# A change to a kernel

A Trainium2 kernel in raw Bass. Each change is traced through the code before it is run; then its result is given, and at the end why.

## The inputs

From the reference program:

~~~python
D_MODEL = 1024
BATCH = 1
SEQ = 1024
DEPTH = 1
DEC_BATCH = 8
DEC_SEQ = 8
PAST_LEN = 4096
PAGE_SIZE = 128
N_META = 16
BLOCK = 128
META_PAD = BLOCK - N_META
A_HEADS = 4
A_DK = 128
A_DV = 128
A_KW = A_HEADS * A_DK
A_VW = A_HEADS * A_DV
A_CONV = 4
A_CONV_CH = 2 * A_KW + A_VW
A_CHUNK = 64
B_HEADS = 8
B_KV_HEADS = 2
B_GROUP = B_HEADS // B_KV_HEADS
B_HD = 64
WINDOW = 128
C_CH = 512
C_CONV = 31
N_BRANCH = 3
BRANCH_W = 512
N_GROUPS = 4
EXP_PER_GROUP = 4
N_EXPERTS = N_GROUPS * EXP_PER_GROUP
TOP_K_IN_GROUP = 2
D_EXPERT = 256
EPS = 1e-6
SPLIT_SIZES = (A_KW, A_KW, A_VW, A_VW, A_HEADS, A_HEADS,
               B_HEADS * B_HD, B_KV_HEADS * B_HD, B_KV_HEADS * B_HD,
               2 * C_CH, N_BRANCH * D_MODEL)
IN_W = sum(SPLIT_SIZES)
kernel_name = 'hybrid_gdn_swa_conformer_hmoe_step'
~~~

## The kernel

This version passes the check below. Parts that the changes do not touch are left out, as marked.

~~~python
import numpy as np
# ... lines 2 to 7 stand in the diff
P = 128
D = 1024
KD = D // P
SEQ, NS, TS, NM = 1024, 8, 8, 16
S = NS * TS
TOK = S + SEQ
ALL = TOK + NM
NT = 1 + SEQ // P
H, DK = 4, 128
CONV, QKV = 4, 3 * H * DK
HB, KVH, HD = 8, 2, 64
W = 128
CC, CT = 512, 31
NG, EPG, E, F = 4, 4, 16, 256
# ... lines 22 to 28 left out
CH = 368
CHS = [(0, CH), (CH, CH), (2 * CH, CH)]
CHP = [(0, CH), (CH, CH), (2 * CH, TOK - 2 * CH)]
EXS, EXP_ = NS * (CONV - 1 + TS), CONV - 1 + NM + SEQ
# ... lines 33 to 35 left out
CI = 0
CU = CI + P
CN = CU + 2 * P
CS = CN + 2 * P
CSS = CS + 2 * P
CL = CSS + 2 * P
CQ = CL + 7 * P
C1 = CQ + NS + 1
# ... lines 44 to 50 stand in the diff
    c = np.zeros((P, NCST), np.float32)
    c[:, CI:CU] = np.eye(P)
    for n, seq in enumerate((seq0, np.zeros(P, int))):
        same = seq[:, None] == seq[None, :]
        upto = same & (i[:, None] <= i[None, :])
        c[:, CU + n * P:CU + (n + 1) * P] = upto
# ... lines 57 to 62 left out
    c[:, CQ:C1] = seq0[:, None] == np.arange(NS + 1)[None, :]
    c[:, C1:CB] = 1.0
    d = i[:, None] + P - np.arange(2 * P)[None, :]
    c[:, CB:CM] = np.where((d >= 0) & (d < W), 0, NEG)
    t = (i % TS)[:, None]
    j = np.arange(W + NM + TS)[None, :]
# ... lines 69 to 75 stand in the diff
        self.sem, self.names, self.next = sem, names.split(), 0
    def __call__(self, name):
        assert self.names[self.next % len(self.names)] == name, (name, self.names, self.next)
        self.next += 1
        return self.sem, 1
    def at(self, n, name):
        return self.sem, n * len(self.names) + (self.names.index(name) + 1)
def wait(e, value):
    sem, v = value
    if not isinstance(v, int) or v > 0:
# ... lines 86 to 103 stand in the diff
    def sem(name):
# ... lines 105 to 111 stand in the diff
    qw = small("qw", 1)
    eps = small("eps", 2)
    sink = small("sink", HB)
    sinkr = small("sinkr", 1)
    alog = small("alog", H)
    dtb = small("dtb", H)
# ... lines 118 to 125 left out
    R1 = up(cursor[0])
    R2 = R1 + KD * ALL
    R3 = R2 + 12 * ALL
    R4, R5, R6 = R3 + 4 * TOK, R3 + 8 * TOK, R3 + 12 * TOK
    RW = R3 + 16 * TOK
    hT = place("hT", R1, KD, ALL)
# ... lines 132 to 145 left out
    at = place("at", R3 + 4 * D, NAT)
# ... lines 147 to 192 left out
    gs = place("gs", RW + 6 * KD * P, 2, CH)
    gm = place("gm", RW + 6 * KD * P + 2 * CH, 2, CH)
    wo = place("wo", RW, KD, D)
    x2 = place("x2", R3, NT, D)
    wr = place("wr", RW + 8 * D, KD, NG + E)
    mst = place("mst", R2 + KD * TOK, KD, P)
# ... lines 199 to 205 stand in the diff
    esel = place("esel", RC + 144, NT, EPG)
    ra = place("ra", RC + 184, NT, E)
    rb = place("rb", RC + 328, NT, EPG)
    rc = place("rc", RC + 368, NT, EPG)
    rd = place("rd", RC + 408, NT, EPG)
# ... lines 211 to 220 stand in the diff
    w_in = A["w_in"][0]
    s_small, s_wat, s_out = sem("small_loaded"), sem("wat_loaded"), sem("outputs_written")
    s_hist, s_x, s_x0 = sem("hist_loaded"), sem("x_loaded"), sem("x0_loaded")
    s_w = [sem(f"w_slot{k}_loaded") for k in range(4)]
# ... lines 225 to 232 stand in the diff
    st = {}
    def steps(key, pe="", act="", dve="", pool=""):
        st[key] = tuple(Steps(sem(f"{key}_{n}"), s) if s else None
                        for n, s in (("pe", pe), ("act", act), ("dve", dve), ("pool", pool)))
    steps("pre", pe="hist", act="histT chistT", dve="vec")
    steps("A1", pe="tr proj", act="sq std", dve="rs h hTt", pool="hT")
# ... lines 239 to 244 left out
    steps("rows", pe="q u", act="q", dve="u")
    steps("l2", pe="ss", act="sq std", dve="norm")
    steps("at", pe="sc trm tra trb pv oT", act="exp PTa oT", dve="sc max den PTm PTb o", pool="q")
    steps("sa", pe="kT sc tr pv oT", act="kT exp PT", dve="qs sc max den o oT")
    steps("gd", pe="G kkpq kv At D1 " + " ".join(f"W{l} X{l}" for l in range(1, 7)) + " u v2 o dS",
          act="eG dec D1 " + " ".join(f"W{l}" for l in range(1, 7)) + " nw o",
          dve="cols arg At PT2 kq A D1 " + "B1 B2 X1 B3 X2 B4 X3 B5 X4 B6 X5 X6" + " vn S",
# ... lines 252 to 261 stand in the diff
        e.drain().then_inc(s_end, 1)
        e.wait_ge(s_end, 4 * k)
    def tile_cols(t):
        return bass.ds(S + P * (t - 1), P) if not isinstance(t, int) else slice(S + P * (t - 1), S + P * t)
    def ds(start, n):
        return slice(start, start + n) if isinstance(start, int) else bass.ds(start, n)
    def b3(ap, n):
        return ap.unsqueeze(2).to_broadcast([ap.shape[0], ap.shape[1], n])
    def b2(ap, n):
        return ap.unsqueeze(1).to_broadcast([ap.shape[0], n, ap.shape[1]])
    block = nc.Block()
    block.__enter__()
    @block.sync
    def _(sp):
        def load(dst, src, s):
            sp.dma_start(dst, src).then_inc(s, 16)
        def store(dst, src):
# ... lines 279 to 285 stand in the diff
        load(nrow[KD + 1:KD + 2, HD:P], A["swa_q_norm_w"], s_small)
        load(n2w[:], A["norm2_w"][0].rearrange("(p k) -> p k", k=KD), s_small)
        load(sink[:], A["swa_sinks"][0].partition_broadcast(P), s_small)
        load(alog[:], A["gdn_a_log"][0].partition_broadcast(P), s_small)
        load(dtb[:], A["gdn_dt_bias"][0].partition_broadcast(P), s_small)
        load(kw[:], A["swa_k_norm_w"][0].partition_broadcast(P), s_small)
# ... lines 292 to 294 left out
        sp.wait_ge(s_init, 1)
# ... lines 296 to 310 left out
        with sp.Fori(1, NT) as t:
            sp.wait_ge(*st["A1"][2].at(t - 1, "h"))
# ... lines 313 to 315 left out
        sp.wait_ge(*st["pre"][1].at(0, "chistT"))
        for k in range(4):
            load_w(ds(P * k, P), k)
        with sp.Fori(1, 3) as i:
            for k in range(4):
                sp.wait_ge(*st["bq"][0].at(i * 4 + k - 4, "proj"))
                load_w(ds(i * 4 * P + k * P, P), k)
        for k in range(4):
            sp.wait_ge(*st["bq"][0].at(8 + k, "proj"))
            load_w(ds(C_Z + P * k, P), k)
        for j in range(4):
            for g in range(2):
                k = 2 * (j % 2) + g
                sp.wait_ge(*(st["bz"][0].at(k, "proj") if j < 2 else
                             st["bu"][0].at(j - 2, ("gate", "value")[g])))
                load_w(ds(C_U + CC * (1 - g) + P * j, P), k)
        sp.wait_ge(*st["rows"][2].at(0, "u"))
        sp.wait_ge(*st["rows"][1].at(0, "q"))
# ... lines 334 to 338 left out
        sp.wait_ge(s_out, st_out["n"])
        sp.sem_inc(s_hq, 1)
        sp.wait_ge(s_end, 4)
# ... lines 342 to 346 left out
        sp.wait_ge(s_end, 8)
        load(vm[:], kv[S:S + NM, 0, P:2 * P], s_vm)
        sp.wait_ge(s_end, 12)
# ... lines 350 to 355 left out
        sp.wait_ge(s_end, 16)
        load(S0[:], A["state_gdn"][0].rearrange("b h k v -> k b h v"), s_S0)
        sp.wait_ge(*st["gd"][2].at(0, "S"))
        store(O["state_gdn_s"][0].rearrange("b h k v -> k b h v"), S0[:])
        sp.wait_ge(*st["gd"][2].at(NT - 1, "S"))
        store(O["state_gdn_p"][0, 0].rearrange("h k v -> k h v"), St[:])
        sp.wait_ge(s_out, st_out["n"])
        sp.sem_inc(s_sT, 1)
# ... lines 364 to 368 left out
                load(bw[:, k, r], A["w_branch"][0, r][:, ds(P * n, P)].rearrange("(k p) n -> p k n", p=P), s_gw[k])
        sp.wait_ge(s_end, 24)
        load_m(0, 0)
        load_m(1, 1)
        with sp.Fori(1, 4) as i:
# ... lines 374 to 402 stand in the diff
        def mm(out, lhsT, rhs, start=True, stop=True):
            return pe.matmul(out, lhsT, rhs, start=start, stop=stop, skip_group_check=True)
        def tr(out, in_):
            n = in_.shape[0]
            return pe.transpose(out, in_, cst[0:n, CI:CI + n])
        pe.wait_ge(s_small, 16 * N_SMALL)
# ... lines 409 to 416 left out
        tr(ps[:, 4, 0:KD + 2], nrow[:]).then_inc(*st["pre"][0]("hist"))
        PA1, AA1, DA1, LA1 = st["A1"]
        PA2, AA2, DA2, _ = st["A2"]
        def a1(t):
# ... lines 421 to 426 left out
            m.then_inc(*PA1("tr"))
# ... lines 428 to 437 left out
        def a2(t):
# ... lines 439 to 443 left out
            tr(ps[:, 5, 0:P], at[:, 520:648]).then_inc(*PA2("qkT"))
# ... lines 445 to 458 left out
        def bq(n, k):
            pe.wait_ge(s_w[k], 16 * (n // 4) + 16 if isinstance(n, int) else n * 4 + 16 - 4 * k)
# ... lines 461 to 467 left out
        PZ, AZ, _, _ = st["bz"]
        for k in range(4):
            pe.wait_ge(s_w[k], 64)
            proj(k, k % 2, CHP, AB.at(10 + k, "ev") if k < 2 else AZ.at(k - 2, "z")).then_inc(*PZ("proj"))
# ... lines 472 to 478 left out
        PL, AL, DL, _ = st["ln"]
        pe.wait_ge(*DU.at(3, "conv"))
        for c, (c0, n) in enumerate(CHP):
            if c:
                pe.wait_ge(*AL.at(c - 1, "std"))
# ... lines 484 to 486 left out
            pe.wait_ge(*AL.at(c, "sq"))
# ... lines 488 to 490 left out
        PR, AR, DR, _ = st["rows"]
# ... lines 492 to 498 left out
        pe.wait_ge(*AL.at(2, "std"))
# ... lines 500 to 502 left out
        P2, A2, D2, _ = st["l2"]
        def l2(n):
            pe.wait_ge(*A2.at(n, "sq"))
# ... lines 506 to 515 left out
        def attend(t, n):
            first = isinstance(n, int)
# ... lines 518 to 563 left out
        PS, AS, DS, _ = st["sa"]
# ... lines 565 to 570 left out
        for b in range(NS):
            for g in range(KVH):
                r = slice(HD * g, HD * (g + 1))
                m0 = 32 * (2 * (b % 2) + g)
                c0 = (W + NM + TS) * (b // 2 % 3)
# ... lines 576 to 603 left out
        def delta(t):
            first = isinstance(t, int)
# ... lines 606 to 623 left out
            for l in range(1, 7):
# ... lines 625 to 631 left out
                heads(lambda h: mm(bank(7, h), G["Dm"][:, h], G["Wt"][:, h])).then_inc(*PG(f"X{l}"))
# ... lines 633 to 680 left out
        PN, AN, DN, _ = st["gn"]
        with pe.Fori(0, H) as h:
            pe.wait_ge(*AN.at(h, "sq"))
# ... lines 684 to 686 left out
            pe.wait_ge(*AN.at(h, "std"))
        end_phase(pe, 6)
        PM, AM, DM, _ = st["mg"]
# ... lines 690 to 711 left out
        PO, AO, DO, LO = st["op"]
        pe.wait_ge(s_wo, 48)
        def outproj(t):
            first = isinstance(t, int)
            rows = S if first else P
            pe.wait_ge(*LO.at(t, "stage"))
# ... lines 718 to 720 left out
            m.then_inc(*PO("mix"))
            pe.wait_ge(*DO.at(t, "h"))
            for k in range(KD):
                m = tr(ps[:, 2 + k // 4, P * (k % 4):P * (k % 4) + rows], he[0:rows, k:D:KD])
            m.then_inc(*PO("tr"))
            pe.wait_ge(*DO.at(t, "hT"))
            for k in range(KD):
                m = mm(ps[0:rows, 4, 0:NG + E], h2t[:, k, 0:rows], wr[:, k], k == 0, k == KD - 1)
            m.then_inc(*PO("rt"))
# ... lines 730 to 770 stand in the diff
            return act.activation(out, in_, fn, **kw)
        e1, e128 = eps[:, 0:1], eps[:, 1:2]
        act.wait_ge(*st["pre"][0].at(0, "hist"))
        f(histT[:].rearrange("p c n -> p (c n)"), ps[:, 0, 0:12 * NHR], ACT.Copy).then_inc(*st["pre"][1]("histT"))
        f(chistT[:, 0:2].rearrange("p c n -> p (c n)"), ps[:, 1, 0:480], ACT.Copy)
        f(chistT[:, 2:4].rearrange("p c n -> p (c n)"), ps[:, 2, 0:480], ACT.Copy).then_inc(*st["pre"][1]("chistT"))
        PA1, AA1, DA1, _ = st["A1"]
        PA2, AA2, DA2, _ = st["A2"]
        act.wait_ge(s_init, 2)
        def a1(t):
            if isinstance(t, int):
                act.wait_ge(s_x0, 32)
            else:
                act.wait_ge(s_x, t * 16)
                act.wait_ge(*DA1.at(t - 1, "rs"))
            f(sqj[:], xt[:], ACT.Square, accum_out=st1[:, 0:1]).then_inc(*AA1("sq"))
            act.drain()
            f(st1[:, 1:2], st1[:, 0:1], ACT.Sqrt, scale=1.0 / D, bias=e1).then_inc(*AA1("std"))
        def a2(t):
# ... lines 790 to 794 left out
            f(at[:, NAT // 2:NAT], ps[:, 3, 0:NAT // 2], ACT.Copy).then_inc(*AA2("at"))
            act.drain()
            f(sq2[:], at[:, 8:8 + NQK], ACT.Square).then_inc(*AA2("sq2"))
# ... lines 798 to 801 left out
            f(kT[:, ds(P * t, P)], ps[:, 5, 0:P], ACT.Copy).then_inc(*AA2("qT"))
# ... lines 803 to 807 left out
        _, AGB, DGB, _ = st["gb"]
# ... lines 809 to 818 left out
        def bq(n, k):
# ... lines 820 to 830 left out
            f(exP(p)[:, CONV - 1:o], ps[:, q + 2, CH - NM:CH], ACT.Copy).then_inc(*AB("ev"))
        def silu(n):
            act.wait_ge(*DB.at(n, "conv"))
            f(qkv[:, ds(n, 1), :], qkv[:, ds(n, 1), :], ACT.Silu).then_inc(*AB("silu"))
# ... lines 835 to 841 left out
        PZ, AZ, _, _ = st["bz"]
# ... lines 843 to 855 left out
        PL, AL, DL, _ = st["ln"]
        for c, (c0, n) in enumerate(CHP):
            act.wait_ge(*DL.at(c, "cent"))
            f(sqb[:, :, 0:n], oc[:, :, c0:c0 + n], ACT.Square).then_inc(*AL("sq"))
            act.wait_ge(*PL.at(c, "var"))
            f(rsb[:, 0, 0:n], ps[:, 7, 0:n], ACT.Sqrt, scale=1.0 / CC, bias=e1).then_inc(*AL("std"))
# ... lines 862 to 866 left out
        PR, AR, DR, _ = st["rows"]
        act.wait_ge(*PR.at(0, "q"))
        f(hq[:, 0, :], ps[0:24, 0:3, :].rearrange("p b n -> p (b n)"), ACT.Copy)
        f(hq[0:3, 1, :], ps[0:3, 3:6, :].rearrange("p b n -> p (b n)"), ACT.Copy).then_inc(*AR("q"))
        P2, A2, D2, _ = st["l2"]
# ... lines 872 to 889 left out
        def attend(t, n):
# ... lines 891 to 895 left out
            f(PT[:, 0:4].rearrange("p h n -> p (h n)"), ps[:, 0:2, :].rearrange("p b n -> p (b n)"),
              ACT.Copy).then_inc(*AT_("PTa"))
# ... lines 898 to 906 left out
        PS, AS, DS, _ = st["sa"]
# ... lines 908 to 910 left out
        f(kTw[:, :, W + NM:], kT[:, 0:S].rearrange("p (b n) -> p b n", b=NS), ACT.Copy).then_inc(*AS("kT"))
# ... lines 912 to 915 left out
        act.wait_ge(*PS.at(0, "tr"))
        f(PTw[:].rearrange("p q n -> p (q n)"), ps[:, 0, :], ACT.Copy)
        f(PTn[:].rearrange("p q n -> p (q n)"), ps[0:NM + TS, 1, :], ACT.Copy).then_inc(*AS("PT"))
# ... lines 919 to 922 left out
        def delta(t):
            first = isinstance(t, int)
# ... lines 925 to 928 left out
            act.wait_ge(*DG.at(t, "cols"))
# ... lines 930 to 934 left out
            f(flat(G["Dt"][:]), ps[:, 6, :], ACT.Copy).then_inc(*AG("D1"))
            for l in range(1, 7):
                act.wait_ge(*PG.at(t, f"W{l}"))
                f(flat(G["Wt"][:]), ps[:, 5, :], ACT.Copy).then_inc(*AG(f"W{l}"))
            act.wait_ge(*PG.at(t, "u"))
            f(flat(G["nwT"][:]), ps[:, 4, :], ACT.Copy, scale=-1.0).then_inc(*AG("nw"))
# ... lines 941 to 947 left out
            cols = slice(0, n) if first else bass.ds(S + NM + P * (t - 1), P)
# ... lines 949 to 954 left out
        PN, AN, DN, _ = st["gn"]
        def gnorm(h):
            f(gnt[:], qkv[:, ds(h, 1), :].rearrange("p a n -> p (a n)"), ACT.Square).then_inc(*AN("sq"))
# ... lines 958 to 962 left out
            m.then_inc(*AN("std"))
# ... lines 964 to 967 left out
        PM, AM, DM, _ = st["mg"]
# ... lines 969 to 979 left out
        merge(0)
        with act.Fori(1, KD) as n:
            merge(n)
        end_phase(act, 7)
        PO, AO, DO, _ = st["op"]
# ... lines 985 to 991 stand in the diff
        outproj(0)
        with act.Fori(1, NT) as t:
            outproj(t)
        _, AR_, DR_, _ = st["rt"]
        act.wait_ge(*DR_.at(0, "gm"))
        f(ra[:, :, 0:NG], ra[:, :, 0:NG], ACT.Exp).then_inc(*AR_("eg"))
# ... lines 998 to 1017 stand in the diff
            return ve.tensor_tensor(out, a, b, op)
        def ts(out, a, s1, op0, s2=None, op1=ALU.bypass):
            return ve.tensor_scalar(out, a, s1, s2, op0, op1)
        def stt(out, a, s, b, op0, op1):
            return ve.scalar_tensor_tensor(out=out, in0=a, scalar=s, in1=b, op0=op0, op1=op1)
# ... lines 1023 to 1035 left out
        PA2, AA2, DA2, _ = st["A2"]
        def a1(t):
            ve.wait_ge(*AA1.at(t, "std"))
            ve.reciprocal(st1[:, 2:3], st1[:, 1:2]).then_inc(*DA1("rs"))
            ve.drain()
            ts(ht[:], xt[:], st1[:, 2:3], ALU.mult).then_inc(*DA1("h"))
            ve.wait_ge(*PA1.at(t, "tr"))
            if not isinstance(t, int):
                ve.wait_ge(*PA1.at(t - 1, "proj"))
                ve.wait_ge(*LA1.at(t - 1, "hT"))
# ... lines 1046 to 1049 left out
        def a2(t):
# ... lines 1051 to 1058 left out
            rs = st2[:, 20:28].rearrange("p (g j) -> p g j", g=2).unsqueeze(3).to_broadcast([P, 2, 4, HD])
# ... lines 1060 to 1064 left out
            tt(kk, kk, b2(kw[:], KVH), ALU.mult).then_inc(*DA2("qk"))
# ... lines 1066 to 1073 left out
        _, AGB, DGB, _ = st["gb"]
# ... lines 1075 to 1080 left out
        ts(tmp36[:], tmp36[:], 0.0, ALU.max).then_inc(*DGB("m"))
# ... lines 1082 to 1086 left out
        stt(ab[:, :, 0:H], tmp36[:], -1.0, b2(alog[:], NT), ALU.mult, ALU.mult).then_inc(*DGB("g"))
        end_phase(ve, 1)
        PB, AB, DB, LB = st["bq"]
        def bq(n, k):
# ... lines 1091 to 1093 left out
            es = ext[:, p, 0:EXS].rearrange("p (b n) -> p b n", b=NS)
# ... lines 1095 to 1143 left out
        PL, AL, DL, _ = st["ln"]
        for c, (c0, n) in enumerate(CHP):
# ... lines 1146 to 1155 left out
        PR, AR, DR, _ = st["rows"]
        ve.wait_ge(*PR.at(0, "u"))
        ve.tensor_copy(hu[:], ps[0:S + CT - 1, 6, :]).then_inc(*DR("u"))
        P2, A2, D2, _ = st["l2"]
# ... lines 1160 to 1206 left out
        PS, AS, DS, _ = st["sa"]
# ... lines 1208 to 1211 left out
        for r in range(4):
            rows, g, n = slice(32 * r, 32 * r + 32), r % 2, W + NM + TS
# ... lines 1214 to 1248 left out
        def delta(t):
            first = isinstance(t, int)
# ... lines 1251 to 1253 left out
            ve.tensor_copy(gsm[:, 0:8], ps[:, 7, 0:8]).then_inc(*DG("cols"))
# ... lines 1255 to 1264 left out
            tt(G["AtT"][:], G["AtT"][:], b2(cc(CS + v * P), H), ALU.mult).then_inc(*DG("At"))
# ... lines 1266 to 1274 left out
            tt(G["Am"][:], hb(5), b3(beta, P), ALU.mult).then_inc(*DG("A"))
# ... lines 1276 to 1278 left out
            tt(G["Dm"][:], b2(ident, H), G["B0"][:], ALU.subtract).then_inc(*DG("D1"))
            tt(G["B1"][:], G["Am"][:], b2(cc(CL + P), H), ALU.mult).then_inc(*DG("B1"))
            for l in range(1, 7):
# ... lines 1282 to 1286 left out
                ve.wait_ge(*PG.at(t, f"X{l}"))
                if l < 6:
                    tt(flat(G["Dm"][:]), flat(G["Dm"][:]), ps[:, 6, :], ALU.subtract)
                tt(flat(G["Dt"][:]), flat(G["Dt"][:]), ps[:, 7, :], ALU.subtract).then_inc(*DG(f"X{l}"))
# ... lines 1291 to 1321 left out
        PN, AN, DN, _ = st["gn"]
        ve.wait_ge(s_sT, 1)
        with ve.Fori(0, H) as h:
            ve.wait_ge(*AN.at(h, "std"))
# ... lines 1326 to 1332 left out
            stt(o[:, S:], raw[:, S + NM:], nvec[:, KD:KD + 1], gstd[:, S:], ALU.mult, ALU.mult).then_inc(*DN("b"))
        end_phase(ve, 6)
        PM, AM, DM, _ = st["mg"]
        with ve.Fori(0, KD) as n:
            for c, (c0, w) in enumerate(CHP):
                q = 3 * n + c
                o = mT[:, ds(n, 1), c0:c0 + w].rearrange("p a n -> p (a n)")
                for r in range(3):
# ... lines 1341 to 1346 left out
                    tt(gm[:, r % 2, 0:w], ps[:, 2 * r + 1, 0:w], gs[:, r % 2, 0:w], ALU.mult).then_inc(*DM(f"m{r}"))
# ... lines 1348 to 1351 left out
        PO, AO, DO, LO = st["op"]
# ... lines 1353 to 1356 left out
        def outproj(t):
            first = isinstance(t, int)
            rows = S if first else P
            x = x2[0:rows, ds(t, 1), :].rearrange("p a n -> p (a n)")
            ve.wait_ge(*PO.at(t, "mix"))
            ve.wait_ge(s_xe, 16 * t + 16)
            tt(x, ps[0:rows, 0:2, :].rearrange("p b n -> p (b n)"), xe[0:rows, :], ALU.add).then_inc(*DO("x2"))
# ... lines 1364 to 1373 stand in the diff
            m.then_inc(*DO("hT"))
# ... lines 1375 to 1380 stand in the diff
        _, AR_, DR_, _ = st["rt"]
        def d(ins):
            ve.drain()
            return ins
        def first_max(hot, x, m, i):
# ... lines 1386 to 1390 left out
            ve.drain()
            ve.tensor_reduce(i, hot, AX.X, ALU.min)
            ve.drain()
            tt(hot, b2(iota4[:], NT), b3(i, EPG), ALU.is_equal)
            ve.drain()
# ... lines 1396 to 1401 stand in the diff
        tt(c4, rl[:, :, NG:].rearrange("p t (g k) -> p t g k", g=NG), g4, ALU.mult)
        ve.drain()
        ve.tensor_reduce(esel[:], comb[:].rearrange("p t (g k) -> p t k g", g=NG), AX.X, ALU.add)
        ve.drain()
        first_max(rb[:], esel[:], r1[:, 2], r1[:, 3])
        stt(rc[:], rb[:], NEG, esel[:], ALU.mult, ALU.add)
# ... lines 1408 to 1442 stand in the diff
        for p in range(2):
            po.memset(ext[:, p, EXS:EXS + CONV - 1], 0.0)
        po.memset(uxt[:, UXS:UXS + CT - 1], 0.0)
        PA1, AA1, DA1, LA1 = st["A1"]
        def a1(t):
            po.wait_ge(*DA1.at(t, "hTt"))
            if isinstance(t, int):
                cp(hT[:, :, 0:S], hTt[:, :, 0:S])
                cp(hT[:, :, TOK:ALL], hTt[:, :, S:S + NM]).then_inc(*LA1("hT"))
            else:
                cp(hT[:, :, tile_cols(t)], hTt[:]).then_inc(*LA1("hT"))
# ... lines 1454 to 1458 left out
        def bq(n, k):
            es = ext[:, k % 2, 0:EXS].rearrange("p (b n) -> p b n", b=NS)
            if not (isinstance(n, int) and n < 2):
                po.wait_ge(*DB.at(n - 2, "conv"))
            cp(es[:, :, 0:CONV - 1],
               histT[:, ds(n, 1), 0:NS * (CONV - 1)].rearrange("p a (b n) -> p (a b) n", b=NS)).then_inc(*LB("hist"))
            po.wait_ge(*AB.at(n, "ev"))
# ... lines 1466 to 1475 left out
        for j in range(4):
            if j:
                po.wait_ge(*DU.at(j - 1, "conv"))
            cp(us[:, :, 0:CT - 1], chistT[:, j].rearrange("p (b n) -> p b n", b=NS)).then_inc(*LU("hist"))
            po.wait_ge(*DU.at(j, "u"))
            cp(utail[:, j, 0:S].rearrange("p (b n) -> p b n", b=NS), us[:, :, CT - 1:])
            cp(utail[:, j, S:], uxt[:, UXS + UXP - (CT - 1):]).then_inc(*LU("tail"))
# ... lines 1483 to 1485 left out
        cp(qst[:], qT[:, :, P:2 * P]).then_inc(*LT_("q"))
        with po.Fori(2, NT) as t:
            po.wait_ge(*PT_.at(t - 2, "sc"))
            cp(kst[:], kT[:, ds(P * (t - 1), 2 * P)])
            cp(qst[:], qT[:, :, ds(P * t, P)]).then_inc(*LT_("q"))
# ... lines 1491 to 1494 left out
        po.drain()
        cp(gsm[:, 16:24], ab[:, 0, :])
        cp(stg[:, :, 0:S + NM], qkv[:, :, 0:S + NM]).then_inc(*LG("stage"))
        with po.Fori(1, NT) as t:
            po.wait_ge(*DG.at(t - 1, "A"))
            po.wait_ge(*PG.at(t - 1, "kv"))
            cp(gsm[:, 16:24], ab[:, ds(t, 1), :].rearrange("p a n -> p (a n)"))
            cp(stg[:], qkv[:, :, bass.ds(S + NM + P * (t - 1), P)]).then_inc(*LG("stage"))
# ... lines 1503 to 1505 left out
        PO, AO, DO, LO = st["op"]
        def outproj(t):
            first = isinstance(t, int)
            rows = S if first else P
            cols = slice(0, S) if first else tile_cols(t)
# ... lines 1511 to 1523 stand in the diff
        "y_prompt": (1, SEQ, D), "y_sample": (NS, TS, D), "state_gdn_p": (1, 1, H, DK, DK),
        "cache_gdn_conv_p": (1, 1, CONV - 1, QKV), "cache_swa_kv_p": (1, 1, W, 2, KVH, HD),
        "cache_meta_kv_p": (1, 1, NM, 2, KVH, HD), "cache_conv_p": (1, 1, CT - 1, CC),
        "state_gdn_s": (1, NS, H, DK, DK), "cache_gdn_conv_s": (1, NS, CONV - 1, QKV),
        "cache_swa_kv_s": (1, NS, W, 2, KVH, HD), "cache_conv_s": (1, NS, CT - 1, CC)}
    return outs
def kernel(**inputs):
# ... lines 1531 to 1535 left out
    A = {k[3:]: nc.dram_tensor(k, v.shape, F32, kind="ExternalInput").ap() for k, v in arrays.items()}
    O = {k: nc.dram_tensor(f"out_{k}", s, F32, kind="ExternalOutput").ap() for k, s in launch_io().items()}
# ... lines 1538 to 1540 left out
~~~

## The check

Each version is built for the chip and then run in the instruction-level simulator with its race detector on. The run must end, and the outputs must be finite and agree with the reference within bounds. A version can fail by a data race, a semaphore race, a deadlock, NaN or inf, wrong values, a read of memory that it has not written, or a refusal by the build. The simulator fills memory that was never written with NaN and refuses most reads of bytes that still belong to an earlier tile.

## Change 1, to the kernel above

~~~diff
--- before.py
+++ after.py
@@ -2,6 +2,8 @@
 import concourse.bass as bass
 from concourse import mybir
 F32 = mybir.dt.float32
+U32 = mybir.dt.uint32
+I32 = mybir.dt.int32
 ALU = mybir.AluOpType
 ACT = mybir.ActivationFunctionType
 AX = mybir.AxisListType
@@ -44,7 +46,14 @@
 CB = C1 + P
 CM = CB + 2 * P
 CR = CM + W + NM + TS
-NCST = CR + HB
+CV = CR + HB
+NSLOT = (2 * TOK - 16) // P + 16
+assert NSLOT % 2 == 0
+CW = CV + NT
+CX = CW + NSLOT
+CY = CX + NT
+NCST = CY + E * E
+NC0 = CV
 def constants():
     i = np.arange(P)
     seq0 = np.where(i < S, i // TS, np.where(i < S + NM, NS, -1 - i))
@@ -69,7 +78,11 @@
     ok = np.where(j < W, j > t, np.where(j < W + NM, True, j - W - NM <= t))
     c[:, CM:CR] = np.where(ok, 0, NEG)
     head = (i // 32 % 2) * 4 + i % 32 // TS
-    c[:, CR:] = head[:, None] == np.arange(HB)[None, :]
+    c[:, CV:CW] = P * np.arange(NT)
+    c[:, CW:CX] = np.arange(NSLOT)
+    c[:, CX:CY] = np.where(np.arange(NT) == 0, i[:, None], S - P + P * np.arange(NT) + i[:, None])
+    c[:, CY:] = (np.arange(E)[None, :] < np.arange(E)[:, None]).reshape(1, -1)
+    c[:, CR:CV] = head[:, None] == np.arange(HB)[None, :]
     return c
 class Steps:
     def __init__(self, sem, names):
@@ -86,18 +99,18 @@
         e.wait_ge(sem, v)
 def build(nc, A, O):
     names = {}
-    def place(name, at, *shape, parts=P):
+    def place(name, at, *shape, parts=P, dt=F32):
         n = int(np.prod(shape))
         assert at + n <= WORDS, (name, at + n, WORDS)
         names[name] = (at, n)
-        return nc.alloc_sbuf_tensor_at(name, [parts, *shape], F32, offset=BASE + 4 * at)
+        return nc.alloc_sbuf_tensor_at(name, [parts, *shape], dt, offset=BASE + 4 * at)
     def up(n):
         return (n + 7) // 8 * 8
     def small(name, *shape):
         at = cursor[0]
         cursor[0] = up(at + int(np.prod(shape)))
         return place(name, at, *shape)
-    cursor = [up(NCST)]
+    cursor = [up(NC0)]
     BASE = (nc.sbuf_base + 63) // 64 * 64
     WORDS = (nc.sbuf_usable_end - BASE) // 4
     sems = {}
@@ -105,7 +118,7 @@
         sems[name] = nc.alloc_semaphore(name)
         return sems[name]
     ps = nc.alloc_psum_tensor("psum", [P, 8, 512], F32)
-    cst = place("cst", 0, NCST)
+    cst = place("cst", 0, NC0)
     nvec = small("nvec", KD + 2)
     n2w = small("n2w", KD)
     dvec = small("dvec", 4, CT + 3)
@@ -199,7 +212,6 @@
     xe = place("xe", R2 + KD * TOK + D, D)
     he = place("he", R2 + KD * TOK + 2 * D, D)
     h2t = place("h2t", R2 + KD * TOK + 3 * D, KD, P)
-    h2 = place("h2", R1, KD, TOK)
     rl = place("rl", RW + 8 * D + 160, NT, NG + E)
     RC = RW + 8 * D + 160 + 184
     comb = place("comb", RC, NT, E)
@@ -211,10 +223,36 @@
     goh = place("goh", RC + 448, NT, NG)
     r1 = place("r1", RC + 488, 8, NT)
     iota4 = place("iota4", RC + 560, EPG)
+    ohs = place("ohs", R1, 2, NT, E)
+    ohm = place("ohm", R1 + 288, NT, E)
+    cnt = place("cnt", R1 + 432, NT + 1, E)
+    slot = place("slot", R1 + 592, NT, E)
+    big = place("big", R1 + 736, NSLOT * E)
+    til = place("til", R1 + 1264, 4, E)
+    slf = place("slf", R1 + 1328, 2, NT)
+    texf = place("texf", R1 + 1352, NSLOT)
+    wts = place("wts", R1 + 1392, 2, NT)
+    sqe = place("sqe", R1 + 1416, D)
+    slu = place("slu", R1 + 2440, 2, NT, dt=U32)
+    tok = place("tok", R1 + 2464, NT, dt=U32)
+    tex = place("tex", R1 + 2480, NSLOT, dt=I32)
+    idx = place("idx", R1 + 2520, NSLOT, dt=U32)
+    zid = place("zid", R1 + 2560, NSLOT, dt=U32)
+    rcs = place("rcs", R1 + 2624 + 4 * D, NCST - NC0)
+    slb = place("slb", R1 + 2944 + 4 * D, 2, NT)
+    slm = place("slm", R1 + 2968 + 4 * D, 2, NT)
+    idc = [place(f"idc{k}", R1 + 2600 + 8 * k, 1, dt=U32) for k in range(2)]
     ew = [place("ew0", R2, 3, 2048), place("ew1", R3 + NT * D, 3, 2048)]
-    hid = place("hid", R2 + 6144, 2, TOK)
-    sg = place("sg", R2 + 6144 + 2 * TOK, 2, CH)
-    assert R2 + 6144 + 2 * TOK + 2 * CH <= R3 and R3 + NT * D + 6144 <= RW
+    xg = place("xg", R2 + 6144, 2, D)
+    xT = place("xT", R2 + 6144 + 2 * D, KD, P)
+    sg = place("sg", R2 + 6144 + 3 * D, 2, P)
+    hid = place("hid", R2 + 6144 + 3 * D + 256, 2, 2, P)
+    yt = place("yt", R2 + 6144 + 3 * D + 768, 2, D)
+    yg = place("yg", R1 + 2624, 2, 2, D)
+    assert R2 + 6144 + 5 * D + 768 <= R3 and R3 + NT * D + 6144 <= RW and NCST - NC0 <= 320 and R1 + 3000 + 4 * D <= R2
+    h2_rows = nc.dram_tensor("h2_rows", [TOK, D], F32).ap()
+    y_slots = nc.dram_tensor("y_slots", [NSLOT * P, D], F32).ap()
+    slot_tok = nc.dram_tensor("slot_tok", [NSLOT * P, 1], U32).ap()
     def cc(a, n=P):
         return cst[:, a:a + n]
     ident = cc(CI)
@@ -225,8 +263,13 @@
     s_end = sem("phase_ended")
     s_vm, s_win, s_S0 = sem("vm_loaded"), sem("win_loaded"), sem("state_loaded")
     s_gw = [sem(f"merge_w{k}_loaded") for k in range(2)]
-    s_wo, s_xe = sem("wo_loaded"), sem("xe_loaded")
+    s_wo, s_xe, s_rc = sem("wo_loaded"), sem("xe_loaded"), sem("routing_constants_loaded")
     s_ew = [sem(f"expert_w{k}_loaded") for k in range(2)]
+    s_h2, s_zt, s_sc, s_idx = (sem(n) for n in ("h2_rows_stored", "table_cleared", "table_scattered", "table_loaded"))
+    s_xg = [sem(f"rows{k}_gathered") for k in range(2)]
+    s_ys = [sem(f"y{k}_stored") for k in range(2)]
+    s_yg = [sem(f"y{k}_gathered") for k in range(2)]
+    s_cast = sem("tables_cast")
     s_vnT, s_vnP, s_vx, s_dS0, s_vx2 = (sem(n) for n in ("samples_wS_out", "samples_v_new", "v_spread", "samples_dS", "samples_S_done"))
     N_SMALL, N_HIST, N_WIN = 12, 7, 3 + NS
     s_init, s_hq, s_sT = sem("init_done"), sem("cache_rows_done"), sem("state_out_done")
@@ -252,10 +295,11 @@
           pool="stage")
     steps("gn", pe="ss", act="sq std", dve="a b")
     steps("mg", pe="g0 b0 g1 b1 g2 b2", act="s0 s1 s2", dve="m0 m1 m2")
-    steps("op", pe="mix tr rt", act="sq std", dve="x2 rs h hT rl", pool="stage h2")
-    steps("rt", act="eg es", dve="gm em w")
-    steps("ch", pe="c", act="s", dve="h")
-    steps("dn", pe="y", dve="acc")
+    steps("op", pe="mix tr rt", act="sq std", dve="x2 rs h hT rl", pool="stage")
+    steps("rt", pe="cnt", act="eg es", dve="gm em oh w tab")
+    steps("gu", pe="tr gu", act="s", dve="xT h")
+    steps("dn", pe="y", act="y0", dve="y1")
+    steps("fin", dve="y")
     phase = {"n": 0}
     marks = {}
     def end_phase(e, k):
@@ -279,7 +323,7 @@
             st_out["n"] += 16
             sp.dma_start(dst, src).then_inc(s_out, 16)
         st_out = {"n": 0}
-        load(cst[:], A["consts"], s_small)
+        load(cst[:], A["consts"][:, 0:NC0], s_small)
         load(nrow[0:KD, :], A["norm1_w"][0].rearrange("(k p) -> k p", p=P), s_small)
         load(nrow[KD:KD + 1, :], A["gdn_norm_w"], s_small)
         load(nrow[KD + 1:KD + 2, 0:HD], A["swa_q_norm_w"], s_small)
@@ -374,29 +418,54 @@
             for k in range(2):
                 sp.wait_ge(*st["mg"][0].at(3 * (2 * i + k) - 4, "b2"))
                 load_m(2 * i + k, k)
-        def load_e(e, k):
-            for m, name in enumerate(("moe_w_gate", "moe_w_up")):
-                load(ew[k][:, m, :], A[name][0][ds(e, 1)].rearrange("e (p k) f -> p (e k f)", k=KD), s_ew[k])
-            load(ew[k][:, 2, :].rearrange("p (k n) -> p k n", k=2),
-                 A["moe_w_down"][0][ds(e, 1)].rearrange("e (k p) n -> p (e k) n", p=P), s_ew[k])
         sp.wait_ge(s_end, 28)
+        load(rcs[:], A["consts"][:, NC0:NCST], s_rc)
         load(wo[:], A["w_out"][0].rearrange("(k p) n -> p k n", p=P), s_wo)
         load(wr[:, :, 0:NG], A["router_group_w"][0].rearrange("(p k) n -> p k n", k=KD), s_wo)
         load(wr[:, :, NG:NG + E], A["router_expert_w"][0].rearrange("(p k) n -> p k n", k=KD), s_wo)
+        load(xe[0:S, :], A["x_sample"].rearrange("b t d -> (b t) d"), s_xe)
+        sp.wait_ge(s_cast, 1)
+        load(slot_tok.rearrange("(p i) a -> p (i a)", p=P), zid[:], s_zt)
+        sp.wait_ge(*st["op"][2].at(0, "x2"))
+        load(xe[:], A["x_prompt"][0][0:P, :], s_xe)
+        sp.wait_ge(*st["op"][2].at(0, "h"))
+        load(h2_rows[0:S, :], he[0:S, :], s_h2)
+        with sp.Fori(1, NT - 1) as t:
+            sp.wait_ge(*st["op"][2].at(t, "x2"))
+            load(xe[:], A["x_prompt"][0][ds(P * t, P), :], s_xe)
+            sp.wait_ge(*st["op"][2].at(t, "h"))
+            load(h2_rows[ds(S + P * (t - 1), P), :], he[:], s_h2)
+        sp.wait_ge(*st["op"][2].at(NT - 1, "h"))
+        load(h2_rows[TOK - P:TOK, :], he[:], s_h2)
+        def load_e(i, k):
+            e = sp.value_load(tex[0:1, ds(i, 1)], min_val=0, max_val=E - 1)
+            for m, name in enumerate(("moe_w_gate", "moe_w_up")):
+                load(ew[k][:, m, :], A[name][0][bass.ds(e, 1)].rearrange("e (p k) f -> p (e k f)", k=KD), s_ew[k])
+            load(ew[k][:, 2, :].rearrange("p (k n) -> p k n", k=2),
+                 A["moe_w_down"][0][bass.ds(e, 1)].rearrange("e (k p) n -> p (e k) n", p=P), s_ew[k])
+        def store_y(i, k):
+            sp.wait_ge(*st["dn"][1].at(i, "y0"))
+            sp.wait_ge(*st["dn"][2].at(i, "y1"))
+            load(y_slots.rearrange("(p i) d -> p i d", p=P)[:, ds(i, 1), :], yt[:, k:k + 1], s_ys[k])
+        sp.wait_ge(s_end, 32)
+        sp.wait_ge(s_sc, 32 * NT)
+        load(idx[:], slot_tok.rearrange("(p i) a -> p (i a)", p=P), s_idx)
+        load_e(0, 0)
         load_e(1, 1)
-        load(xe[0:S, :], A["x_sample"].rearrange("b t d -> (b t) d"), s_xe)
-        with sp.Fori(1, NT) as t:
-            sp.wait_ge(*st["op"][2].at(t - 1, "x2"))
-            load(xe[:], A["x_prompt"][0][ds(P * (t - 1), P), :], s_xe)
-        sp.wait_ge(s_end, 32)
-        load_e(0, 0)
-        with sp.Fori(1, E // 2) as i:
+        with sp.Fori(0, (NSLOT - 2) // 2) as j:
             for k in range(2):
-                sp.wait_ge(*st["dn"][0].at((2 * i + k - 1) * 2 * NT - 1, "y"))
-                load_e(2 * i + k, k)
-        sp.wait_ge(s_end, 36)
-        store(O["y_sample"].rearrange("b t d -> (b t) d"), x2[0:S, 0, :])
-        store(O["y_prompt"][0].rearrange("(t p) d -> p t d", p=P), x2[:, 1:NT, :])
+                i = 2 * j + k
+                sp.wait_ge(*st["dn"][0].at(i, "y"))
+                load_e(i + 2, k)
+                store_y(i, k)
+        for k in range(2):
+            store_y(NSLOT - 2 + k, k)
+        for t in range(NT):
+            sp.wait_ge(*st["fin"][2].at(t, "y"))
+            if t == 0:
+                store(O["y_sample"].rearrange("b t d -> (b t) d"), x2[0:S, 0, :])
+            else:
+                store(O["y_prompt"][0, P * (t - 1):P * t, :], x2[:, t, :])
         sp.wait_ge(s_out, st_out["n"])
     @block.tensor
     def _(pe):
@@ -730,41 +799,49 @@
         outproj(0)
         with pe.Fori(1, NT) as t:
             outproj(t)
+        pe.wait_ge(*st["rt"][2].at(0, "oh"))
+        mm(ps[:, 5, 0:NT * E], cc(CU + P), ohm[:].rearrange("p t e -> p (t e)"))
+        mm(ps[:, 6, 0:NT * E], cc(C1), ohm[:].rearrange("p t e -> p (t e)")).then_inc(*st["rt"][0]("cnt"))
         end_phase(pe, 8)
-        PXC, _, DXC, _ = st["ch"]
-        PY, _, DY, _ = st["dn"]
-        def expert(e, k, w):
-            first = isinstance(e, int) and e == 0
+        PGU, AGU, DGU, _ = st["gu"]
+        PY, AY, DY, _ = st["dn"]
+        def turn(i, k, w):
+            pe.wait_ge(s_xg[k], w)
+            for a in range(KD):
+                m = tr(ps[:, a // 4, P * (a % 4):P * (a % 4 + 1)], xg[:, k, a:D:KD])
+            m.then_inc(*PGU("tr"))
+        def gate_up(i, k, w):
             pe.wait_ge(s_ew[k], w)
-            for ft in range(2):
-                for c, (c0, n) in enumerate(CHP):
-                    q = (e * 2 + ft) * 3 + c
-                    b = (3 * ft + c) % 2
-                    if not (first and ft == 0 and c < 2):
-                        pe.wait_ge(*DXC.at(q - 2, "h"))
-                    for m_ in range(2):
-                        for a in range(KD):
-                            m = mm(ps[:, 2 * b + m_, 0:n],
-                                   ew[k][:, m_, F * a + P * ft:F * a + P * (ft + 1)], h2[:, a, c0:c0 + n],
-                                   a == 0, a == KD - 1)
-                    m.then_inc(*PXC("c"))
-            pe.wait_ge(*DXC.at(e * 6 + 5, "h"))
-            for t in range(NT):
-                rows = S if t == 0 else P
-                for f in range(2):
-                    q = (e * NT + t) * 2 + f
-                    if not (first and t < 2):
-                        pe.wait_ge(*DY.at(q - (2 if t == 0 else 4), "acc"))
-                    for a in range(2):
-                        m = mm(ps[0:rows, 4 + 2 * (t % 2) + f, :], hid[:, a, 0:S] if t == 0 else hid[:, a, tile_cols(t)],
-                               ew[k][:, 2, D * a + 512 * f:D * a + 512 * (f + 1)], a == 0, a == 1)
-                    m.then_inc(*PY("y"))
-        for k in range(2):
-            expert(k, k, 48)
-        with pe.Fori(1, E // 2) as i:
-            for k in range(2):
-                expert(2 * i + k, k, 48 * i + 48)
-        end_phase(pe, 9)
+            pe.wait_ge(*DGU.at(i, "xT"))
+            for m_ in range(2):
+                for ft in range(2):
+                    for a in range(KD):
+                        m = mm(ps[:, 2 + k, 2 * P * m_ + P * ft:2 * P * m_ + P * (ft + 1)],
+                               ew[k][:, m_, F * a + P * ft:F * a + P * (ft + 1)], xT[:, a], a == 0, a == KD - 1)
+            m.then_inc(*PGU("gu"))
+        def down(i, k):
+            pe.wait_ge(*DGU.at(i, "h"))
+            if not (isinstance(i, int) and i < 2):
+                pe.wait_ge(*AY.at(i - 2, "y0"))
+                pe.wait_ge(*DY.at(i - 2, "y1"))
+            for f in range(2):
+                for a in range(2):
+                    m = mm(ps[:, 4 + 2 * k + f, :], hid[:, k, a], ew[k][:, 2, D * a + 512 * f:D * a + 512 * (f + 1)],
+                           a == 0, a == 1)
+            m.then_inc(*PY("y"))
+        turn(0, 0, 16)
+        gate_up(0, 0, 48)
+        turn(1, 1, 16)
+        with pe.Fori(0, (NSLOT - 2) // 2) as j:
+            for k in (1, 0):
+                i = 2 * j + 2 - k
+                u = j if k else j + 1
+                gate_up(i, k, 48 * u + 48)
+                turn(i + 1, 1 - k, 16 * (j + 1) + 16)
+                down(i - 1, 1 - k)
+        gate_up(NSLOT - 1, 1, 24 * NSLOT)
+        down(NSLOT - 2, 0)
+        down(NSLOT - 1, 1)
     @block.scalar
     def _(act):
         def f(out, in_, fn, **kw):
@@ -985,7 +1062,7 @@
         def outproj(t):
             rows = S if isinstance(t, int) else P
             act.wait_ge(*DO.at(t, "x2"))
-            f(he[0:rows, :], x2[0:rows, ds(t, 1), :].rearrange("p a n -> p (a n)"), ACT.Square,
+            f(sqe[0:rows, :], x2[0:rows, ds(t, 1), :].rearrange("p a n -> p (a n)"), ACT.Square,
               accum_out=st1[0:rows, 0:1]).then_inc(*AO("sq"))
             act.drain()
             f(st1[0:rows, 1:2], st1[0:rows, 0:1], ACT.Sqrt, scale=1.0 / D, bias=eps[0:rows, 0:1]).then_inc(*AO("std"))
@@ -998,20 +1075,29 @@
         act.wait_ge(*DR_.at(0, "em"))
         f(r1[:, 4], r1[:, 4], ACT.Exp).then_inc(*AR_("es"))
         end_phase(act, 8)
-        PXC, AXC, DXC, _ = st["ch"]
-        def expert(e):
-            for ft in range(2):
-                for c, (c0, n) in enumerate(CHP):
-                    q = (e * 2 + ft) * 3 + c
-                    b = (3 * ft + c) % 2
-                    act.wait_ge(*PXC.at(q, "c"))
-                    if not (isinstance(e, int) and e == 0 and ft == 0 and c < 2):
-                        act.wait_ge(*DXC.at(q - 2, "h"))
-                    f(sg[:, b, 0:n], ps[:, 2 * b, 0:n], ACT.Silu).then_inc(*AXC("s"))
-        expert(0)
-        with act.Fori(1, E) as e:
-            expert(e)
-        end_phase(act, 9)
+        PGU, AGU, DGU, _ = st["gu"]
+        PY, AY, DY, _ = st["dn"]
+        def silu_gate(i, k):
+            act.wait_ge(*PGU.at(i, "gu"))
+            if not (isinstance(i, int) and i == 0):
+                act.wait_ge(*DGU.at(i - 1, "h"))
+            f(sg[:].rearrange("p f n -> p (f n)"), ps[:, 2 + k, 0:2 * P], ACT.Silu).then_inc(*AGU("s"))
+        def y0(i, k, w):
+            act.wait_ge(*PY.at(i, "y"))
+            if w is not None:
+                act.wait_ge(s_ys[k], w)
+            f(yt[:, k, 0:512], ps[:, 4 + 2 * k, :], ACT.Copy).then_inc(*AY("y0"))
+        silu_gate(0, 0)
+        for i in (1, 2):
+            silu_gate(i, i % 2)
+            y0(i - 1, (i - 1) % 2, None)
+        with act.Fori(1, (NSLOT - 2) // 2) as j:
+            for k in (1, 0):
+                silu_gate(2 * j + 2 - k, k)
+                y0(2 * j + 1 - k, 1 - k, 16 * j)
+        silu_gate(NSLOT - 1, 1)
+        for k in range(2):
+            y0(NSLOT - 2 + k, k, 8 * NSLOT - 16)
     @block.vector
     def _(ve):
         def tt(out, a, b, op):
@@ -1364,10 +1450,10 @@
             ve.wait_ge(*AO.at(t, "std"))
             ve.reciprocal(st1[0:rows, 2:3], st1[0:rows, 1:2]).then_inc(*DO("rs"))
             ve.drain()
+            if not first:
+                ve.wait_ge(s_h2, 16 * t)
             ts(he[0:rows, :], x, st1[0:rows, 2:3], ALU.mult).then_inc(*DO("h"))
             ve.wait_ge(*PO.at(t, "tr"))
-            if not first:
-                ve.wait_ge(*LO.at(t - 1, "h2"))
             for f in range(2):
                 m = tt(h2t[:, 4 * f:4 * f + 4, 0:rows], ps[:, 2 + f, :].rearrange("p (k n) -> p k n", k=4)[:, :, 0:rows],
                        b3(n2w[:, 4 * f:4 * f + 4], rows), ALU.mult)
@@ -1375,6 +1461,9 @@
             ve.wait_ge(*PO.at(t, "rt"))
             tt(rl[0:rows, ds(t, 1), :].rearrange("p a n -> p (a n)"), ps[0:rows, 4, 0:NG + E], rbias[0:rows, :], ALU.add)\
                 .then_inc(*DO("rl"))
+        ve.memset(zid[:], 0)
+        ve.wait_ge(s_rc, 16)
+        ve.tensor_copy(tok[:], rcs[:, CX - NC0:CY - NC0]).then_inc(s_cast, 1)
         outproj(0)
         with ve.Fori(1, NT) as t:
             outproj(t)
@@ -1396,6 +1485,8 @@
         ve.drain()
         gl = rl[:, :, 0:NG]
         first_max(goh[:], gl, r1[:, 0], r1[:, 1])
+        ve.memset(goh[S:P, 0, :], 0.0)
+        ve.drain()
         tt(ra[:, :, 0:NG], gl, b3(r1[:, 0], NG), ALU.subtract).then_inc(*DR_("gm"))
         g4 = goh[:].unsqueeze(3).to_broadcast([P, NT, NG, EPG])
         c4 = comb[:].rearrange("p t (g k) -> p t g k", g=NG)
@@ -1408,35 +1499,108 @@
         ve.drain()
         first_max(rd[:], rc[:], r1[:, 4], r1[:, 5])
         tt(r1[:, 4], r1[:, 4], r1[:, 2], ALU.subtract).then_inc(*DR_("em"))
+        for k, hot in enumerate((rb, rd)):
+            tt(ohs[:, k].rearrange("p t (g k) -> p t g k", g=NG), g4,
+               hot[:].unsqueeze(2).to_broadcast([P, NT, NG, EPG]), ALU.mult)
+        ve.drain()
+        tt(ohm[:], ohs[:, 0], ohs[:, 1], ALU.add).then_inc(*DR_("oh"))
         ve.wait_ge(*AR_.at(0, "es"))
         ve.tensor_reduce(r1[:, 6], ra[:, :, 0:NG], AX.X, ALU.add)
-        tt(rc[:], rd[:], b3(r1[:, 4], EPG), ALU.mult)
         ve.drain()
         stt(r1[:, 7], r1[:, 4], 1.0, r1[:, 6], ALU.add, ALU.mult)
-        tt(rc[:], rc[:], rb[:], ALU.add)
         ve.drain()
         ve.reciprocal(r1[:, 7], r1[:, 7])
         ve.drain()
-        tt(rc[:], rc[:], b3(r1[:, 7], EPG), ALU.mult)
-        ve.drain()
-        tt(c4, g4, rc[:].unsqueeze(2).to_broadcast([P, NT, NG, EPG]), ALU.mult).then_inc(*DR_("w"))
+        ts(wts[:, 0], r1[:, 7], 1.0, ALU.mult)
+        tt(wts[:, 1], r1[:, 7], r1[:, 4], ALU.mult).then_inc(*DR_("w"))
+        ve.wait_ge(*st["rt"][0].at(0, "cnt"))
+        ve.memset(cnt[:, 0, :], 0.0)
+        tot = ps[:, 6, 0:NT * E].rearrange("p (t e) -> p t e", e=E)
+        for t in range(NT):
+            ve.drain()
+            tt(cnt[:, t + 1, :], cnt[:, t, :], tot[:, t, :], ALU.add)
+        ve.drain()
+        tt(slot[:], ps[:, 5, 0:NT * E].rearrange("p (t e) -> p t e", e=E), cnt[:, 0:NT, :], ALU.add)
+        b16 = big[:, 0:E * NT].rearrange("p (e m) -> p e m", m=NT)
+        tt(b16, b3(cnt[:, NT, :], NT), b2(rcs[:, 0:CW - NC0], E), ALU.is_gt)
+        ve.drain()
+        ve.tensor_reduce(til[:, 0], b16, AX.X, ALU.add)
+        ve.drain()
+        bee = big[:, 0:E * E].rearrange("p (e f) -> p e f", f=E)
+        tt(bee, b2(til[:, 0], E), rcs[:, CY - NC0:].rearrange("p (e f) -> p e f", f=E), ALU.mult)
+        ve.drain()
+        ve.tensor_reduce(til[:, 1], bee, AX.X, ALU.add)
+        ve.drain()
+        tt(til[:, 2], til[:, 0], til[:, 1], ALU.add)
+        bie = big[:].rearrange("p (i e) -> p i e", e=E)
+        tt(bie, b2(til[:, 2], NSLOT), b3(rcs[:, CW - NC0:CX - NC0], E), ALU.is_le)
+        ve.drain()
+        ve.tensor_reduce(texf[:], bie, AX.X, ALU.add)
+        ve.drain()
+        ts(texf[:], texf[:], float(E - 1), ALU.min)
+        for k in range(2):
+            for to, x in ((slf, slot[:]), (slb, b2(til[:, 1], NT))):
+                tt(ohm[:], ohs[:, k], x, ALU.mult)
+                ve.drain()
+                ve.tensor_reduce(to[:, k], ohm[:], AX.X, ALU.add)
+                ve.drain()
+        rank, first, m_ = (x[:].rearrange("p k t -> p (k t)") for x in (slf, slb, slm))
+        brm = big[:, 0:2 * NT * NT].rearrange("p (a m) -> p a m", m=NT)
+        tt(brm, b3(rank, NT), b2(rcs[:, 0:CW - NC0], 2 * NT), ALU.is_gt)
+        ve.drain()
+        ve.tensor_reduce(m_, brm, AX.X, ALU.add)
+        stt(rank, rank, float(NSLOT), first, ALU.mult, ALU.add)
+        ve.drain()
+        stt(rank, m_, float(1 - NSLOT * P), rank, ALU.mult, ALU.add)
+        ve.drain()
+        ts(rank, rank, float(NSLOT * P - 1 - NSLOT), ALU.add)
+        ve.drain()
+        ve.tensor_copy(slu[:], slf[:])
+        ve.tensor_copy(tex[:], texf[:]).then_inc(*DR_("tab"))
         end_phase(ve, 8)
-        PXC, AXC, DXC, _ = st["ch"]
-        PY, _, DY, _ = st["dn"]
-        with ve.Fori(0, E) as e:
-            for ft in range(2):
-                for c, (c0, n) in enumerate(CHP):
-                    b = (3 * ft + c) % 2
-                    ve.wait_ge(*AXC.at((e * 2 + ft) * 3 + c, "s"))
-                    tt(hid[:, ft, c0:c0 + n], ps[:, 2 * b + 1, 0:n], sg[:, b, 0:n], ALU.mult).then_inc(*DXC("h"))
-            for t in range(NT):
-                rows = S if t == 0 else P
-                for f in range(2):
-                    ve.wait_ge(*PY.at((e * NT + t) * 2 + f, "y"))
-                    x = x2[0:rows, t, 512 * f:512 * (f + 1)]
-                    stt(x, ps[0:rows, 4 + 2 * (t % 2) + f, :], comb[0:rows, t, ds(e, 1)], x, ALU.mult, ALU.add)\
-                        .then_inc(*DY("acc"))
-        end_phase(ve, 9)
+        PGU, AGU, DGU, _ = st["gu"]
+        PY, AY, DY, _ = st["dn"]
+        def columns(i):
+            ve.wait_ge(*PGU.at(i, "tr"))
+            for f in range(2):
+                m = tt(xT[:, 4 * f:4 * f + 4], ps[:, f, :].rearrange("p (k n) -> p k n", k=4),
+                       b3(n2w[:, 4 * f:4 * f + 4], P), ALU.mult)
+            m.then_inc(*DGU("xT"))
+        def hidden(i, k):
+            ve.wait_ge(*AGU.at(i, "s"))
+            if not (isinstance(i, int) and i < 2):
+                ve.wait_ge(*PY.at(i - 2, "y"))
+            tt(hid[:, k], ps[:, 2 + k, 2 * P:4 * P].rearrange("p (f n) -> p f n", f=2), sg[:], ALU.mult)\
+                .then_inc(*DGU("h"))
+        def y1(i, k, w):
+            ve.wait_ge(*PY.at(i, "y"))
+            if w is not None:
+                ve.wait_ge(s_ys[k], w)
+            ve.tensor_copy(yt[:, k, 512:D], ps[:, 5 + 2 * k, :]).then_inc(*DY("y1"))
+        columns(0)
+        hidden(0, 0)
+        for i in (1, 2):
+            columns(i)
+            hidden(i, i % 2)
+            y1(i - 1, (i - 1) % 2, None)
+        with ve.Fori(1, (NSLOT - 2) // 2) as j:
+            for k in (1, 0):
+                columns(2 * j + 2 - k)
+                hidden(2 * j + 2 - k, k)
+                y1(2 * j + 1 - k, 1 - k, 16 * j)
+        columns(NSLOT - 1)
+        hidden(NSLOT - 1, 1)
+        for k in range(2):
+            y1(NSLOT - 2 + k, k, 8 * NSLOT - 16)
+        for t in range(NT):
+            rows = S if t == 0 else P
+            ve.wait_ge(s_yg[t % 2], 32 * (t // 2) + 32)
+            x = x2[0:rows, t, :]
+            for k in range(2):
+                m = stt(x, yg[0:rows, t % 2, k], wts[0:rows, k, t:t + 1], x, ALU.mult, ALU.add)
+                if k == 0:
+                    ve.drain()
+            m.then_inc(*st["fin"][2]("y"))
     @block.gpsimd
     def _(po):
         cp = po.tensor_copy
@@ -1511,13 +1675,41 @@
             if not first:
                 po.wait_ge(*PO.at(t - 1, "mix"))
             cp(mst[:, :, 0:rows], mT[:, :, cols]).then_inc(*LO("stage"))
-            po.wait_ge(*DO.at(t, "hT"))
-            cp(h2[:, :, cols], h2t[:, :, 0:rows]).then_inc(*LO("h2"))
         outproj(0)
         with po.Fori(1, NT) as t:
             outproj(t)
+        po.wait_ge(*st["rt"][2].at(0, "tab"))
+        po.wait_ge(s_zt, 16)
+        for t in range(NT):
+            rows = S if t == 0 else P
+            for k in range(2):
+                po.indirect_dma_start(out=slot_tok, out_offset=bass.IndirectOffsetOnAxis(ap=slu[0:rows, k, t:t + 1], axis=0),
+                                      in_=tok[0:rows, t:t + 1], in_offset=None).then_inc(s_sc, 16)
         end_phase(po, 8)
-        end_phase(po, 9)
+        PGU, AGU, DGU, _ = st["gu"]
+        def gather(i, k):
+            cp(idc[k][:], idx[:, ds(i, 1)])
+            po.drain()
+            po.indirect_dma_start(out=xg[:, k], out_offset=None, in_=h2_rows,
+                                  in_offset=bass.IndirectOffsetOnAxis(ap=idc[k][:], axis=0)).then_inc(s_xg[k], 16)
+        po.wait_ge(s_idx, 16)
+        po.wait_ge(s_h2, 16 * NT)
+        gather(0, 0)
+        gather(1, 1)
+        with po.Fori(0, (NSLOT - 2) // 2) as j:
+            for k in range(2):
+                po.wait_ge(*PGU.at(2 * j + k, "tr"))
+                gather(2 * j + k + 2, k)
+        for k in range(2):
+            po.wait_ge(s_ys[k], 8 * NSLOT)
+        for t in range(NT):
+            rows = S if t == 0 else P
+            if t >= 2:
+                po.wait_ge(*st["fin"][2].at(t - 2, "y"))
+            for k in range(2):
+                po.indirect_dma_start(out=yg[0:rows, t % 2, k], out_offset=None, in_=y_slots,
+                                      in_offset=bass.IndirectOffsetOnAxis(ap=slu[0:rows, k, t:t + 1], axis=0))\
+                    .then_inc(s_yg[t % 2], 16)
     block.__exit__(None, None, None)
 def launch_io():
     outs = {
~~~

### Trace

1. The hunks in order.
- U32 and I32 are added.
- The constants grow by CV, CW, CX and CY, and `cst` now ends at NC0 = CV.
- `place` takes `dt`.
- `h2` is dropped. Routing buffers go at R1, expert buffers at R2, and three DRAM scratch tensors are added.
- New semaphores appear: s_rc, s_h2, s_zt, s_sc, s_idx, s_xg, s_ys, s_yg, s_cast. The step lists for op, rt, gu, dn and fin change.
- SP gets the table, row, weight and y traffic. PE gets counts in banks 5 and 6, then turn, gate_up and down.
- ACT squares into `sqe`, then runs silu and y0. DVE builds the routing tables and runs columns, hidden, y1 and fin. Pool scatters and gathers.

2. Sizes. NSLOT = (2176 - 16)//128 + 16 = 32, which is even. NCST - NC0 = 9 + 32 + 9 + 256 = 306, at most 320. In R1: ohs 0-288, ohm 288-432, cnt 432-592, slot 592-736, big 736-1248, til 1264-1328, slf 1328-1346, texf 1352-1384, wts 1392-1410, sqe 1416-2440, slu 2440-2458, tok 2464-2473, tex 2480-2512, idx 2520-2552, zid 2560-2592, idc 2600 and 2608, yg 2624-6720, rcs 6720-7026, slb 7040-7058, slm 7064-7082. R2 = R1 + 8832, so all fit and none overlap. The R2 buffers end at 12032, below 12*1104 = 13248.

3. Do the R2 buffers hit live data? `he` sits at R2+10752 to 11776 and `yt` at 9984 to 12032. The last store of `he` to h2_rows must end before y1(0). Pool waits `s_h2, 16 * NT` before gather(0), PE waits s_xg, and y0 and y1 follow PE's "y". That chain closes it.

4. The out-projection loop. SP loads xe for tile t+1 after x2(t): t = 0 gives x_prompt[0:128], and t = 7 gives rows 896 on, for tile 8. `ve.wait_ge(s_h2, 16 * t)` precedes the write of `he`, and at that moment only t stores exist, so the count is unambiguous. `h2t` loses its Pool reader, and the PE reader is covered by DVE's wait on "rt" of t-1. SP's s_cast wait needs only s_rc, which SP itself loaded earlier, so no cycle forms.

5. Are the routing formulas right? `cc(CU + P)` is an inclusive triangle, so the rank r is 1-based. m = #{128a < r} = floor((r-1)/128)+1. The final value is 32r + first + m(1-4096) + 4095 - 32, which equals 32p + tile with p = r-1-128(m-1) and tile = first+m-1. That matches `"(p i) a -> p (i a)"`. Ranks reach 1088 at most, and nine thresholds cover that. Tiles number at most (2176 + 16*127)//128 = 32. The weights are 1/r17 and r14/r17, as before. Tile 0 rows 64 on are zeroed through `goh`. Who initialises those rows of `rl` is not printed.

6. DVE neighbours in the routing chain, since each op reads what the one before wrote. The Trainium skill's Vector engine page says that the pipeline flush after an op does not make a same-engine read-after-write safe. The kernel places `ve.drain()` for this. Going through the chain:
- cnt: a drain heads every trip, and one follows the last trip.
- b16 to til[:, 0] to bee to til[:, 1]: a drain stands between each pair.
- Then come `tt(til[:, 2], til[:, 0], til[:, 1], ALU.add)`, the Python view `bie = ...`, and `tt(bie, b2(til[:, 2], NSLOT), b3(...), ALU.is_le)`. The view emits nothing, so the two instructions are adjacent, with no drain and no wait. The second reads the 16 words the first writes.
- texf, ohm, slf, slb, brm and rank: each has a drain before its dependent read.

7. Does anything else order that pair? The `tt` on til[:, 2] carries no `then_inc`, and DVE has no wait between the two. No held instruction can be argued either: both read and write SBUF at partition 0. The read of til[:, 2] is therefore unordered after its write. On a stale read, til[:, 2] holds whatever lay in R1 before, and tex would name wrong experts.

8. The remaining DVE work. `m_` and `rank` are written back to back, but they are independent, and a drain precedes the stt that joins them. In fin, a drain stands between the two stt on x.

9. Expert pipeline on PE. Trip j = 0, k = 1: gate_up(1,1,48), turn(2,0,32), down(0,0). Then k = 0: gate_up(2,0,96), turn(3,1,32), down(1,1). Slot 0's second weight load brings 96 and its second gather brings 32, so both agree. Last trip j = 14: gate_up(29) with 720, gate_up(30) with 768. After the loop gate_up(31) waits 768 = 16 loads of 48. Bank 2+k is rewritten by gate_up(i) only after xT(i), which follows hidden(i-1) on DVE. Transposes of i+1 follow the wait on xT(i), so banks 0 and 1 have been read.

10. What does down wait for on trip 0? In the loop i is a register expression, so down(2j) waits `AY.at(2j - 2)`, which is 2j - 1: the value -1 at j = 0. Whether a register wait on -1 passes at once is not stated by the Trainium skill, so this stays open as a secondary risk of a hang. down(2j+1) waits 0 at j = 0.

11. y path. y0(2j) waits s_ys[0] at 16j, and stores 0 to 2j-2 number j. The last wait is 240 = 15*16. Pool then waits 256. s_yg is 32*(t//2)+32, with fin(t-2) gating reuse. y0 and y1 read banks 4+2k and 5+2k, which are different banks. `sg` waits h(i-1), and `hid` waits y(i-2). These counts agree.

12. Weighing. Sizes, counts and slot arithmetic hold. The pair on `til[:, 2]` is unordered on every schedule and is met in the routing phase, before the expert loop where the -1 wait sits. With the race detector on, the forecast is a data race on SBUF at til[:, 2].

Verdict before the run: it fails with a data race (chance of passing: 8 in 100).

### Result

The version failed with a data race.

~~~text
RaceCondition: Single-core race (core 0)
READ(til_164) without proper synchronization with prior op WRITE(til_164) which is DVE instruction #1293, but this READ is only synchronized with DVE instructions through #1292.
Prior Instruction I-5360 : DVE TensorTensor out=[dt.float32@til_164_set+32:[[64, 128], [1, 16]]] in=[dt.float32@til_164_set:[[64, 128], [1, 16]], dt.float32@til_164_set+16:[[64, 128], [1, 16]]] op=AluOpType.add 
Current Instruction I-5361 : DVE TensorTensor out=[dt.float32@big_163_set:[[512, 128], [1, 512]]] in=[dt.float32@til_164_set+32:[[64, 128], [0, 32], [1, 16]], dt.float32@rcs_174_set+9:[[306, 128], [1, 32], [0, 16]]] op=AluOpType.is_le 
~~~

## Why change 1 failed

Another version passed the same check. Against the failing version (the hunks that bear on the fault; 3 others are left out):

~~~diff
--- before.py
+++ after.py
@@ -830,18 +837,21 @@
                            a == 0, a == 1)
             m.then_inc(*PY("y"))
         turn(0, 0, 16)
-        gate_up(0, 0, 48)
+        gate_up(0, 0, 32)
         turn(1, 1, 16)
-        with pe.Fori(0, (NSLOT - 2) // 2) as j:
+        def pair(j):
             for k in (1, 0):
                 i = 2 * j + 2 - k
                 u = j if k else j + 1
-                gate_up(i, k, 48 * u + 48)
+                gate_up(i, k, 32 * u + 32)
                 turn(i + 1, 1 - k, 16 * (j + 1) + 16)
-                down(i - 1, 1 - k)
-        gate_up(NSLOT - 1, 1, 24 * NSLOT)
-        down(NSLOT - 2, 0)
-        down(NSLOT - 1, 1)
+                down(i - 1, 1 - k, 16 * (j + 1))
+        pair(0)
+        with pe.Fori(1, (NSLOT - 2) // 2) as j:
+            pair(j)
+        gate_up(NSLOT - 1, 1, 16 * NSLOT)
+        down(NSLOT - 2, 0, 8 * NSLOT)
+        down(NSLOT - 1, 1, 8 * NSLOT)
     @block.scalar
     def _(act):
         def f(out, in_, fn, **kw):
@@ -1532,6 +1542,7 @@
         ve.tensor_reduce(til[:, 1], bee, AX.X, ALU.add)
         ve.drain()
         tt(til[:, 2], til[:, 0], til[:, 1], ALU.add)
+        ve.drain()
         bie = big[:].rearrange("p (i e) -> p i e", e=E)
         tt(bie, b2(til[:, 2], NSLOT), b3(rcs[:, CW - NC0:CX - NC0], E), ALU.is_le)
         ve.drain()
~~~

The message names DVE #1293, I-5360, writing `til_164_set+32` over 16 words. That is `tt(til[:, 2], til[:, 0], til[:, 1], ALU.add)`. I-5361, `tt(bie, b2(til[:, 2], NSLOT), ..., ALU.is_le)`, reads the same 16 words, repeated 32 times. Between them stands only the Python view `bie = ...`, which emits no instruction. The `tt` carries no `then_inc`, and DVE meets no wait or drain there. The last `ve.drain()` stands before I-5360, so the read is synchronized only through #1292.

The deciding rule is in the message and in the Vector engine page of the Trainium skill: queue order and the pipeline flush do not make a same-engine read-after-write safe.

The repair is the `ve.drain()` added after the `til[:, 2]` write. It orders the read after the write, so it cures the race; the other hunk listed does not touch it.

On a chip this is likely harm, not run: that page measured stale reads on trn2 of the tail of a tile that the previous op wrote, about 32 bf16 columns, and here the whole write is 16 words. A stale `til[:, 2]` would corrupt `texf` and so the expert number that SP loads from `tex`.

The trace in hindsight. The forecast was right. Step 6 decided it by walking the routing chain pair by pair, and step 7 closed off any other ordering. The recounted values stand: NSLOT 32, 306 routing constants, weight waits 720 and 768, store waits 240 and 256.

Step 5 left the unprinted contents of `rl` rows open. Step 10's doubt, the wait on -1 in `down` at j = 0, is not settled by this result, since the race was reported first. The passing version does not have it: `pair(0)` runs with plain integers, so `i < 2` skips those waits, and the loop starts at 1.

To carry over. When a change adds a long chain of small Vector operations in raw Bass, check each write against the very next instruction that reads it: a line that only builds a view separates nothing, so a drain or semaphore wait must stand between them.
